# A change to a kernel

A Trainium2 kernel in raw Bass. Each change is traced through the code before it is run; then its result is given, and at the end why.

## The inputs

From the reference program:

~~~python
D_MODEL = 1024
BATCH = 1
SEQ = 256
DEPTH = 2
N_A_LAYERS = DEPTH // 2
N_B_LAYERS = DEPTH - N_A_LAYERS
CONV_WIDTH = 3
FFN_HIDDEN = -(-8 * D_MODEL // (3 * 256)) * 256
N_HEADS = 16
N_KV_GROUPS = 4
HEADS_PER_GROUP = N_HEADS // N_KV_GROUPS
HEAD_DIM = 64
L_CMP = 32
D_CMP = 16
L_SLC = 64
N_SEL = 16
WINDOW = 512
CMP_HIDDEN = 256
Q_BLOCK = 64
N_KV_SETS = 6
RMS_EPS = 1e-5
NEG_INF = -1e30
FORCE_BONUS = 1e4
DEPTH_2 = 1
ATTN_WIDTH = D_MODEL // 2
ATTN_HEAD_DIM = 64
N_ATTN_HEADS = ATTN_WIDTH // ATTN_HEAD_DIM
MLSTM_WIDTH = D_MODEL - ATTN_WIDTH
N_MLSTM_HEADS = 4
MLSTM_HEAD_DIM = MLSTM_WIDTH // N_MLSTM_HEADS
MLSTM_CHUNK = 64
CONV_WIDTH_2 = 4
DILATED_PATTERNS = ((128, 1), (512, 4), (2048, 16))
ATTN_BLOCK = 128
ATTN_SCALE = ATTN_HEAD_DIM ** -0.5
D_FF = ((8 * D_MODEL // 3 + 255) // 256) * 256
N_MOD = 6
RMS_EPS_2 = 1e-6
IN_COLS = sum(IN_SPLITS)
_drawn_inputs = setup_inputs
def setup_inputs(seed=0):
    out = dict(first_inputs(seed))
    for name, value in second_inputs(seed + 1).items():
        if name != "x":
            out[name + "_2"] = value
    return out
def setup_inputs(seed=0):
    import zlib
    import numpy as np
    out = dict(_drawn_inputs(seed))
    spreads = {}
    factors = {'kv_norm': 7.14,
     'cmp_pe_k': 8.0,
     'cmp_pe_v': 8.0,
     'b_norm': 8.0,
     'f_norm': 2.959,
     'g_mix_2': 4.337,
     'b_conv_2': 64.0,
     'b_igate_2': 200.0,
     'q_norm_g_2': 8.0,
     'k_norm_g_2': 8.0,
     'mlstm_norm_g_2': 19.65,
     'g_ffn_2': 4.078}
    for name, (base, spread) in spreads.items():
        noise = np.random.default_rng([zlib.crc32(name.encode()), seed]).standard_normal(out[name].shape)
        drawn = base * np.exp(spread * noise) if base else spread * noise
        out[name] = __import__('jax').numpy.asarray(drawn.astype(out[name].dtype))
    for name, factor in factors.items():
        out[name] = (out[name] * factor).astype(out[name].dtype)
    return out
~~~

## The kernel

This version passes the check below. Parts that the changes do not touch are left out, as marked.

~~~python
from contextlib import ExitStack
import concourse.bass as bass
from concourse import mybir
F32 = mybir.dt.float32
F32R = mybir.dt.float32r
ALU = mybir.AluOpType
ACT = mybir.ActivationFunctionType
AX_X = mybir.AxisListType.X
P = 128
T = 256
TT = T // P
D = 1024
KT = D // P
FFN = 2816
FT = FFN // P
NH, NG = 16, 4
HD = 64
NH2 = 8
# ... lines 19 to 32 left out
KV = F0 + FT
QG = KV + 6
WO = QG + 4
# ... lines 36 to 66 left out
def layer_kernel(nc, t, out, last_stage=7):
    ctx = ExitStack()
    def sb(name, shape, dt=F32, on=ctx):
        return on.enter_context(nc.sbuf_tensor(name, shape, dt))
# ... lines 71 to 76 left out
    opa_hi = sb("opa_hi", [P, KT, T], F32R)
    opa_lo = sb("opa_lo", [P, KT, T], F32R)
# ... lines 79 to 82 left out
    rstd = sb("rstd", [P, T])
    ident = sb("ident", [P, P])
    ones = sb("ones", [P, P])
# ... lines 86 to 89 left out
    mod = sb("mod", [P, 48])
# ... lines 91 to 105 left out
    gates = sb("gates", [P, TT, 48])
# ... lines 107 to 111 left out
    cmp_bias = sb("cmp_bias", [P, TT, NH, 16], on=over_c)
    over_c.close()
    comb = sb("comb", [16, 2, T])
    any_vis = sb("any_vis", [P, TT])
# ... lines 116 to 118 left out
    sel4 = sb("sel4", [NM, NM, P])
    small = sb("small", [P, 64])
    cfac = sb("cfac", [P, TT, NH])
    over = ExitStack()
    ada_acc = sb("ada_acc", [P, 6 * D], on=over)
# ... lines 124 to 129 stand in the diff
    v_m = sb("v_m", [P, TT, 512], on=over)
    og_s = sb("og_s", [P, NM, T], on=over)
    a_col = sb("a_col", [P, TT, NM], on=over)
    sb("pad_a", [P, 8192 - 7168 - 8], on=over)
    ctx.push(over)
    over_b = ExitStack()
    opb_hi = sb("opb_hi", [P, KT, T], F32R, on=over_b)
    opb_lo = sb("opb_lo", [P, KT, T], F32R, on=over_b)
    d_raw = sb("d_raw", [P, 2, 2, D], on=over_b)
    d_hi = sb("d_hi", [P, 2, D], F32R, on=over_b)
# ... lines 140 to 148 stand in the diff
    x_cmp = sb("x_cmp", [P, 2, NG, 288], on=over_x)
    over_x.close()
    e_odd = sb("e_odd", [P, 2, 768], on=over_b)
    c_tmp = sb("c_tmp", [P, 2 * T], on=over_b)
    sb("pad_x", [P, 2 * NG * 288 - 2 * 768 - 2 * T], on=over_b)
    over_x = ExitStack()
    b_cmp = sb("b_cmp", [P, 16, NG, 16], on=over_x)
    over_x.close()
    bias_h = sb("bias_h", [P, 2, 384], on=over_b)
    sb("pad_h", [P, 1024 - 768], on=over_b)
# ... lines 159 to 161 left out
    w2_k = sb("w2_k", [P, 2, 2, HD], on=over_b)
    w2_v = sb("w2_v", [P, 2, HD], on=over_b)
    over_b.close()
    over_b = ExitStack()
# ... lines 166 to 180 left out
    ps = ctx.enter_context(nc.psum_tensor("ps", [P, 8, 512], F32))
# ... lines 182 to 192 left out
    g_done, g_evac = sem("g_done"), sem("g_evac")
    d_done, tail_done = sem("d_done"), sem("tail_done")
    opa_hi_made, opa_made = sem("opa_hi_made"), sem("opa_made")
    opb_hi_made, opb_made = sem("opb_hi_made"), sem("opb_made")
    csil_made = sem("csil_made")
    ada_added, ada_summed, mod_made = sem("ada_added"), sem("ada_summed"), sem("mod_made")
# ... lines 199 to 203 left out
    gu_made, gate_scaled, k_copied, r_turned = sem("gu_made"), sem("gate_scaled"), sem("k_copied"), sem("r_turned")
# ... lines 205 to 208 left out
    kc_done, kc_made = sem("kc_done"), sem("kc_made")
    gate_done, gate_exp, gate_turned, gates_made = (sem("gate_done"), sem("gate_exp"), sem("gate_turned"),
                                                    sem("gates_made"))
    cs_done, cs_shift, cs_exp, cs_made = sem("cs_done"), sem("cs_shift"), sem("cs_exp"), sem("cs_made")
    pct_done, pct_made = sem("pct_done"), sem("pct_made")
    bias_made = sem("bias_made")
    scored, shifted, exp_made, scaled = sem("scored"), sem("shifted"), sem("exp_made"), sem("scaled")
    pt_done, pt_copied, pv_done = sem("pt_done"), sem("pt_copied"), sem("pv_done")
# ... lines 217 to 226 left out
    dve_own = sem("dve_own")
# ... lines 228 to 231 left out
    def halves(ap):
        return ap.rearrange("p k (two n) -> p k two n", two=2)
    def pair(bank, n=T):
        return ps[:, bank, 0:2 * n].rearrange("p (a n) -> p a n", a=2)
# ... lines 236 to 242 stand in the diff
        return g_raw[:, slot, :, :].rearrange("p k n -> p (k n)").rearrange("p (l n) -> p l n", l=16)
    def par_col(name, i=0, n=1):
        return par[:, ROWS[name] + i:ROWS[name] + i + n]
    def raw_step(g):
        c = CHUNK_OF[g]
        return raw_cols(c % 2, g % 2, CHUNKS[c][0] == "pair")
    def raw_cols(slot, half, paired):
        if paired:
            return halves(g_raw[:, slot, :, :])[:, :, :, half * P:(half + 1) * P]
        return g_raw[:, slot, :, half * 256:(half + 1) * 256]
    def part_view(parts, g, paired):
        return halves(parts[:, g % 2, :, :]) if paired else parts[:, g % 2, :, :]
    def mod_col(i):
        return mod[:, i:i + 1]
    q_t = ybuf
    r_next = gu[:, 0, 0, :]
    r_sq = gu[:, 0, 1, :]
    pct = gu[:, 0, :, :]
# ... lines 261 to 269 stand in the diff
    def norm_index(n):
        return n if n < 5 else n - 1
    def e_of(h):
        return (e_even if h // 2 % 2 else e_odd)[:, h % 2, :]
    SOFTMAX = ((1, 0, 0, 256), (1, 1, 256, 256), (0, 0, 512, 128), (0, 1, 640, 128))
    PT_NSA = 3 * NH // 2
    def c4(ap):
        return ap.rearrange("p (x n) -> p x n", n=16)
    A_FILL = {"n0": 0, "n1": 1, "n2": 2, "attn": 3, "n5": 4, "mix": 5, "n6": 6}
    B_FILL = {"b": 4, "n3": 12}
    def piece_ready(eng, n, j):
        if n == 0:
            eng.wait_ge(x_loaded[j // 2], 16)
        elif n in (1, 3, 6):
            eng.wait_ge(g_evac, evacs({1: AO, 3: WO, 6: MO}[n] + j))
# ... lines 285 to 302 left out
        for first, n, w in ((BG, 4, t["a_w_in"][0]), (AO, 4, t["a_w_out"][0]), (KV, 6, t["w_kv"]),
                            (QG, 4, t["b_w_qg"][0]), (WO, 4, t["b_w_o"][0]),
                            (MX, 14, t["w_in_2"][0]), (MO, 4, t["w_out_2"][0])):
# ... lines 306 to 426 left out
        for a, lo, w in ((1, 0, 256), (0, 256, 128)):
# ... lines 428 to 450 left out
        for lo, w in ((0, 256), (256, 128)):
# ... lines 452 to 493 left out
    def _(act):
        def split_g(g):
            if g >= glimit:
                return
            c = CHUNK_OF[g]
            act.wait_ge(g_loaded[c % 2], 32 * (c // 2 + 1))
            if g >= 2:
                act.wait_ge(g_done, g - 1)
            paired = CHUNKS[c][0] == "pair"
            act.activation(part_view(g_hi, g, paired), raw_step(g), ACT.Copy).then_inc(g_hi_made, 1)
        def gained_hi(n, j, buf, signal, gain, first=0):
# ... lines 505 to 590 left out
        for h, made in ((0, first_hi), (1, g_hi_made)):
            ks = slice(4 * h, 4 * h + 4)
            act.wait_ge(first_loaded[h], 32)
            act.activation(part_view(g_hi, 0, True)[:, ks], raw_step(0)[:, ks], ACT.Copy).then_inc(made, 1)
# ... lines 595 to 601 left out
        for i in range(8):
            act.wait_ge(g_done, CV + i + 1)
            if i >= 2:
                act.wait_ge(g_evac, i - 1)
            act.activation(gu[:, i % 2, 0, :], ps[:, gbank(CV + i), 0:T], ACT.Copy).then_inc(c_copied, 1)
            if i >= 1:
                split_g(CV + i + 2)
        act.activation(csil[:, :], par_col("c_2", 0, 8), ACT.Silu).then_inc(csil_made, 1)
        act.wait_ge(side_loaded, 64)
        act.activation(qg_hi[:, :, :], qg_raw[:, :, :], ACT.Copy).then_inc(side_hi, 1)
        act.activation(if_hi[:, :, 0:NM], if_raw[:, :, 0:NM], ACT.Copy)
        act.activation(if_hi[:, :, 32:36], if_raw[:, :, NM:2 * NM], ACT.Copy).then_inc(side_hi, 1)
        for s in range(4):
            split_g(BG + s + 2)
            act.wait_ge(g_evac, BG + s + 1)
            act.activation(opb_hi[:, 2 * s:2 * s + 2, :], ybuf[:, 2 * s:2 * s + 2, :], ACT.Copy).then_inc(opb_hi_made, 1)
# ... lines 618 to 620 left out
        if last_stage >= 3:
# ... lines 622 to 630 left out
            def pad_copies(s):
                act.wait_ge(g_evac, evacs(KV + s))
                act.wait_ge(pad_made, 2)
                tiles = kv_tiles(s)
                x = x_cmp[:, s, :, :].rearrange("p (t two) n -> p t two n", two=2)
                act.activation(x[0:HD, :, 0, 0:T], tiles[0:HD], ACT.Copy)
                act.activation(x[HD:P, :, 0, 0:T - 1], tiles[0:HD, :, 1:T], ACT.Copy).then_inc(kv_copied, 1)
            def key_copies(s):
                act.wait_ge(g_evac, evacs(KV + s))
                tiles = kv_tiles(s)
                k = k_dup[:, (s - 2) // 2, :, :].rearrange("p (t two) n -> p t two n", two=2)
                act.activation(k[0:HD, :, 0, :], tiles[0:HD], ACT.Copy)
                act.activation(k[HD:P, :, 0, :], tiles[0:HD], ACT.Copy).then_inc(kv_copied, 1)
# ... lines 644 to 652 left out
            split_g(QG)
            split_g(QG + 1)
            act.wait_ge(cmp_hid_done, 2)
            for a in range(2):
                src = ps[:, 1, a * 64:(a + 1) * 64].rearrange("p (g n) -> p g n", g=NG)
                act.activation(vrep[:, a, :].rearrange("p (g h n) -> p g h n", g=NG, h=4),
                               src.unsqueeze(2).to_broadcast([P, NG, 4, 16]), ACT.Silu).then_inc(cmp_hid_silu, 1)
            act.wait_ge(gate_scaled, 1)
# ... lines 661 to 667 stand in the diff
                for a, b, lo, w in SOFTMAX:
                    x = e_of(h)[:, lo:lo + w]
                    i = 4 * e + 2 * a + b
                    last = act.activation(x, x, ACT.Exp, bias=nmax[:, j % 2, i:i + 1], scale=-1.0,
                                          accum_out=zsum[:, j % 2, i:i + 1])
# ... lines 673 to 683 stand in the diff
                if 1 <= j < NH // 2 + 1:
                    for q in range(3):
# ... lines 686 to 698 stand in the diff
        if last_stage >= 5:
            for j in range(4):
                squares(4, j)
            act.wait_ge(ms_made, 1)
            act.activation(r_next, r_next, ACT.Sqrt, scale=1.0 / D).then_inc(rms_made, 1)
            act.activation(rstd[:, :], rstd[:, :], ACT.Sqrt).then_inc(rms_made, 1)
            hi_of_y([(opa_hi, opa_hi_made, Y_BASE[5], 0)])
            def evac_values(s):
# ... lines 707 to 709 left out
                act.activation(v[:, :, n * T:(n + 1) * T], pair(gbank(MX + s)), ACT.Copy).then_inc(act_evac, 1)
            def evac_conv(s):
# ... lines 712 to 715 left out
                act.activation(zpad[:, :, 4:T + 4], pair(gbank(MX + s)), ACT.Copy).then_inc(act_evac, 1)
            def tap_conv(s):
                act.wait_ge(act_evac, s - 3)
                for a in range(2):
                    i = 2 * ((s - 5) // 2) + a
                    act.activation(qk_m[:, i, :], zpad[:, a, 1:T + 1], ACT.Identity, scale=par_col("w_conv_2", i),
                                   bias=par_col("b_conv_2", i)).then_inc(conv_tapped, 1)
# ... lines 723 to 726 left out
            def head_squares(s):
                b = MX_COLS[s]
                act.wait_ge(g_evac, evacs(MX + s))
# ... lines 730 to 735 left out
            def head_root(s):
# ... lines 737 to 739 left out
                act.activation(y, y, ACT.Exp, scale=-0.5).then_inc(qk_root, 1)
            def dil_exps(p):
                for e in range(2):
                    act.wait_ge(shifted, NH + 2 * p + e + 1)
# ... lines 744 to 747 left out
            def dil_copies(p):
                act.wait_ge(pt_done, PT_NSA + 2 * p + 1)
                if p >= 1:
                    act.wait_ge(pv_done, NH + 2 * p)
                act.activation(pt_dil[:, 0:512], ps[:, 2, :], ACT.Copy).then_inc(pt_copied, 1)
                act.wait_ge(pt_done, PT_NSA + 2 * p + 2)
                act.activation(pt_dil[:, 512:768], ps[:, 3, 0:T], ACT.Copy).then_inc(pt_copied, 1)
            def dil_out(p):
                act.wait_ge(pv_done, NH + 2 * p + 2)
                act.activation(dil_hi[:, p, :], ps[:, 3, T:2 * T], ACT.Copy).then_inc(opa_hi_made, 1)
# ... lines 758 to 861 left out
    def _(dve):
        links = [0]
        def own(ins):
            links[0] += 1
            ins.then_inc(dve_own, 1)
            dve.wait_ge(dve_own, links[0])
        def split_g(g):
            if g >= glimit:
                return
            paired = CHUNKS[CHUNK_OF[g]][0] == "pair"
            dve.wait_ge(g_hi_made, g + 1)
            dve.tensor_tensor(part_view(g_lo, g, paired), raw_step(g), part_view(g_hi, g, paired).bitcast(F32),
                              ALU.subtract).then_inc(g_lo_made, 1)
        def add_squares(n, pieces=(1, 2, 3)):
            for j in pieces:
                dve.wait_ge(sq_made, 4 * norm_index(n) + j + 1)
                ins = dve.tensor_tensor(ybuf[:, 0:2, :], ybuf[:, 0:2, :], ybuf[:, 2 * j:2 * j + 2, :], ALU.add)
# ... lines 879 to 882 left out
        def norm_parts(scale, fills):
            for hi, lo, hi_signal, hi0, lo_signal, gain, bias in fills:
# ... lines 885 to 889 left out
                for k in range(KT):
# ... lines 891 to 894 left out
                    if bias is None:
                        ins = dve.tensor_tensor(lo[:, k, :], ybuf[:, k, :], h, ALU.subtract)
                    else:
                        ins = dve.scalar_tensor_tensor(out=lo[:, k, :], in0=ybuf[:, k, :], scalar=mod_col(bias + k),
                                                       in1=h, op0=ALU.add, op1=ALU.subtract)
                    ins.then_inc(lo_signal, 1)
        def gained_lo(j, hi, lo, hi_signal, hi0, lo_signal, gain, first=0):
            for k in (2 * j, 2 * j + 1):
                dve.wait_ge(hi_signal, hi0 + k + 1)
                dve.scalar_tensor_tensor(out=lo[:, k, :], in0=xres[:, k, :], scalar=par_col(gain, first + k),
                                         in1=hi[:, k, :].bitcast(F32), op0=ALU.mult,
                                         op1=ALU.subtract).then_inc(lo_signal, 1)
# ... lines 907 to 911 left out
        def split_d(dslot, slot, n, j):
            dve.wait_ge(d_hi_made, n)
            dve.tensor_tensor(d_lo[:, dslot, :], d_raw[:, slot, j, :], d_hi[:, dslot, :].bitcast(F32),
                              ALU.subtract).then_inc(d_lo_made, 1)
        def ada_pair(f, i, q):
            m0 = 24 * f + q
            dve.wait_ge(ada_loaded[q % 2], i * 32 + 16 * (m0 // 2 + 1))
            acc = ada_acc[:, bass.ds(i * 512 + 3072 * f, 512)]
            for half in range(2):
                k, raw = 2 * q + half, ada_raw[:, q % 2, half, :]
                if k == 0:
                    ins = dve.tensor_scalar(acc, raw, csil[:, 0:1], None, ALU.mult)
                else:
                    dve.wait_ge(ada_added, i * 8 + 48 * f + k)
                    ins = dve.scalar_tensor_tensor(out=acc, in0=raw, scalar=csil[:, k:k + 1], in1=acc,
# ... lines 927 to 935 stand in the diff
        def ffn(f, norm, fill=None, gain=None, bias=None, follow=None):
            g0, d0, c0, dc0 = FFNS[f], FT * f, CHUNK_OF[FFNS[f]], FT // 2 * f
            def step(i, r, tail=False, ahead=False, first=False):
                s4 = i * 4
                g, u = gu[:, r % 2, 0, :], gu[:, r % 2, 1, :]
                if f < 2:
                    dve.wait_ge(g_done, s4 + (g0 + r + 1))
                    dve.tensor_tensor(gu[:, r % 2, :, :], pair(gbank(g0 + r)),
                                      rstd[:, :].unsqueeze(1).to_broadcast([P, 2, T]), ALU.mult).then_inc(gu_made, 1)
# ... lines 945 to 950 left out
                if not tail and not ahead:
                    c = c0 + (r + 2) // 2
                    dve.wait_ge(g_hi_made, s4 + (g0 + r + 3))
                    dve.tensor_tensor(part_view(g_lo, g0 + r, True), raw_cols(c % 2, r % 2, True),
                                      part_view(g_hi, g0 + r, True).bitcast(F32), ALU.subtract).then_inc(g_lo_made, 1)
                dve.wait_ge(hid_hi_made, s4 + (d0 + r + 1))
                dve.tensor_tensor(hid_lo[:, r % 2, :], u, hid_hi[:, r % 2, :].bitcast(F32),
                                  ALU.subtract).then_inc(hid_lo_made, 1)
# ... lines 959 to 979 left out
            if f == 1:
                dve.wait_ge(mod_made, 1)
# ... lines 982 to 990 left out
            for j in range(4):
# ... lines 992 to 995 left out
                if f < 2:
                    x = xres[:, 2 * j:2 * j + 2, :]
                    dve.tensor_tensor(x, pair(j), x, ALU.add).then_inc(res_added, 1)
# ... lines 999 to 1001 left out
                for k in (2 * j, 2 * j + 1):
                    ins = dve.scalar_tensor_tensor(out=xres[:, k, :], in0=pair(j)[:, k % 2, :], scalar=mod_col(40 + k),
# ... lines 1004 to 1011 left out
        for h, hi, lo in ((0, first_hi, first_lo), (1, g_hi_made, g_lo_made)):
            ks = slice(4 * h, 4 * h + 4)
# ... lines 1014 to 1039 left out
        for i in range(2):
            c = slice(32 * i, 32 * i + NM)
            ins = dve.tensor_tensor(if_lo[:, :, c], if_raw[:, :, NM * i:NM * i + NM], if_hi[:, :, c].bitcast(F32),
# ... lines 1043 to 1073 left out
        if last_stage >= 3:
# ... lines 1075 to 1078 left out
            dve.memset(x_cmp[HD:P, :, :, 255:256], 0.0).then_inc(pad_made, 1)
# ... lines 1080 to 1083 left out
            def cmp_blocks(w):
                pe = par_col("cmp_pe_v" if w else "cmp_pe_k", 0, 16)
                for q in range(2):
                    x = x_cmp[:, w, :, 16 * q:16 * q + 256].rearrange("p g (n l two) -> p l g n two", l=8, two=2)
                    e = pe[:, 8 * q:8 * q + 8].unsqueeze(2).unsqueeze(3).to_broadcast([P, 8, NG, 16])
                    dve.tensor_tensor(b_cmp[:, 8 * q:8 * q + 8, :, :], x[:, :, :, :, 0], e, ALU.add).then_inc(b_cmp_made, 1)
            for s in range(6):
                g = KV + s
                dve.wait_ge(g_done, g + 1)
                tiles = pair(gbank(g))
# ... lines 1094 to 1100 left out
                else:
# ... lines 1102 to 1109 left out
                    else:
                        k = k_dup[:, (s - 2) // 2, :, :].rearrange("p (t two) n -> p t two n", two=2)
                        dve.tensor_copy(k[0:HD, :, 1, :], kv[HD:P])
                        dve.tensor_copy(k[HD:P, :, 1, :], kv[HD:P]).then_inc(k_copied, 1)
# ... lines 1114 to 1124 left out
                if s >= 4:
                    split_g(QG + s - 4)
                    ada_pair(0, 5, s - 2)
            def evac_q(s):
                g = QG + s
                dve.wait_ge(g_done, g + 1)
                evac(dve.scalar_tensor_tensor(out=q_t[:, 2 * s:2 * s + 2, :], in0=pair(gbank(g)), scalar=HD ** -0.5,
                                              in1=r_both, op0=ALU.mult, op1=ALU.mult), g)
# ... lines 1133 to 1143 stand in the diff
            dve.wait_ge(consts, c_block1)
# ... lines 1145 to 1159 stand in the diff
                f = fac[:, s, i0:i0 + 4]
                own(dve.reciprocal(f, zsum[:, s, i0:i0 + 4]))
                f4 = f.rearrange("p (a b) -> p a b", a=TT)
                own(dve.tensor_tensor(f4, f4, gates[:, :, 3 * h + 1:3 * h + 3], ALU.mult))
                for a, b, lo, w in SOFTMAX:
                    x = e_of(h)[:, lo:lo + w]
                    i = i0 + 2 * a + b
                    last = dve.tensor_scalar(x, x, fac[:, s, i:i + 1], None, ALU.mult)
                last.then_inc(scaled, 1)
            def shift(h):
                dve.wait_ge(scored, h + 1)
                dve.wait_ge(bias_made, h + 1)
                for a, b, lo, w in SOFTMAX:
                    i = 4 * (h % 2) + 2 * a + b
                    src = ps[:, 2 * (h % 2) + (1 - a), b * w:(b + 1) * w]
                    bias = bias_h[:, h % 2, 0:256] if a else bias_h[:, h % 2, 256:384]
# ... lines 1176 to 1214 stand in the diff
        if last_stage >= 5:
            total = gu[:, 1, :, :]
            for j in range(1, 4):
                dve.wait_ge(sq_made, 4 * 4 + j + 1)
                ins = dve.tensor_tensor(total, ybuf[:, 0:2, :] if j == 1 else total, ybuf[:, 2 * j:2 * j + 2, :], ALU.add)
                if j < 3:
                    own(ins)
# ... lines 1222 to 1226 left out
            dve.scalar_tensor_tensor(out=r_next, in0=rstd[:, :], scalar=1e-6 * D, in1=ps[:, 0, T:2 * T],
                                     op0=ALU.mult, op1=ALU.add).then_inc(ms_made, 1)
# ... lines 1229 to 1235 left out
            def scale_residual(s):
                for k in (2 * s, 2 * s + 1):
                    ins = dve.scalar_tensor_tensor(out=xres[:, k, :], in0=xres[:, k, :],
# ... lines 1239 to 1241 left out
            def scale_heads(s):
                dve.wait_ge(qk_root, s + (3 if s < 2 else 5))
                for k in (2 * MX_COLS[s], 2 * MX_COLS[s] + 1):
                    ins = dve.scalar_tensor_tensor(out=qk_a[:, k, :], in0=qk_a[:, k, :],
# ... lines 1246 to 1248 left out
            def gate_rows():
# ... lines 1250 to 1257 left out
                dve.tensor_tensor(rows[:, 6, :], rows[:, 2, :], rows[:, 4, :], ALU.add).then_inc(rows_made, 1)
            def dil_shift(p):
                dve.wait_ge(consts, c_dil)
                for e in range(2):
                    dve.wait_ge(scored, NH + 2 * p + e + 1)
# ... lines 1263 to 1267 left out
            def dil_normalize(p):
                for e in range(2):
                    dve.wait_ge(exp_made, NH + 2 * p + e + 1)
# ... lines 1271 to 1285 left out
            def conv(n):
                for w in (1, 2, 3):
                    for a in range(2):
# ... lines 1289 to 1293 left out
                        ins = dve.scalar_tensor_tensor(out=qk_m[:, i, :], in0=zpad[:, a, 1 + w:T + 1 + w],
# ... lines 1295 to 1365 left out
        if last_stage >= 6:
# ... lines 1367 to 1392 left out
            for m in range(NM):
                if m + 2 < NM:
                    mixed(m + 2)
                dve.wait_ge(opa_hi_made, 8 * A_FILL["mix"] + 5 + m)
                dve.tensor_tensor(opa_lo[:, 4 + m, :], mix[:, m, :], opa_hi[:, 4 + m, :].bitcast(F32),
                                  ALU.subtract).then_inc(opa_made, 1)
            for s in range(4):
                dve.wait_ge(g_done, MO + s + 1)
                for a in range(2):
                    k = 2 * s + a
                    ins = dve.scalar_tensor_tensor(out=xres[:, k, :], in0=pair(gbank(MO + s))[:, a, :],
# ... lines 1404 to 1413 left out
    def _(pe):
        def g_step(g, hi, lo, ready, tokens_out=False, waited=False, ks=range(KT), first_half=None):
            slot = g % 2
            b = gbank(g)
            if not waited and ks[0] == 0:
                pe.wait_ge(g_hi_made, g + 1)
                pe.wait_ge(g_lo_made, g + 1)
                if g >= 4:
                    g_free(g - 4)
            for k in ks:
                ready(k)
                if first_half is not None:
                    hi, lo = first_half if k < 4 else (opa_hi, opa_lo)
                for a in range(2):
                    for n, (w, x) in enumerate(((g_hi, hi), (g_hi, lo), (g_lo, hi))):
                        wt, xt = w[:, slot, k, :], x[:, k, :]
                        st = dict(start=(k == 0 and a == 0 and n == 0), stop=(k == KT - 1 and n == 2),
                                  skip_group_check=True)
                        if tokens_out:
                            mm = pe.matmul(pair(b)[:, a, :], xt[:, a * P:(a + 1) * P], wt, **st)
                        else:
                            mm = pe.matmul(pair(b)[:, a, :], wt[:, a * P:(a + 1) * P], xt, **st)
            if ks[-1] == KT - 1:
                mm.then_inc(g_done, 1)
        def g_free(g):
            for f, first in enumerate(FFNS):
                if first <= g < first + FT:
                    pe.wait_ge(hid_made, FT * f + g - first + 1)
# ... lines 1442 to 1445 left out
            pe.wait_ge(g_evac, evacs(g))
        def no_wait(k):
            pass
        def filled(signal, before, per=1):
            return lambda k: pe.wait_ge(signal, before + k // per + 1)
        def a_filled(fill):
            return filled(opa_made, 8 * A_FILL[fill])
        def sum_squares(n):
            pe.wait_ge(sq_added, norm_index(n) + 1)
            for k in (0, 1, 6, 7) if n == 6 else (0, 1):
                if k == 6:
                    pe.wait_ge(sq_made, 4 * norm_index(n) + 4)
                mm = pe.matmul(ps[:, 0, 0:T], ones[:, :], ybuf[:, k, :], start=(k == 0), stop=(k == (7 if n == 6 else 1)))
# ... lines 1459 to 1467 stand in the diff
            pe.wait_ge(consts, c_gain)
            for k in range(KT):
                if k % 2 == 0:
                    pe.wait_ge(sq_made, 4 * 4 + k // 2 + 1)
                pe.matmul(ps[:, 0, T:2 * T], gain_sq[:, k, :], ybuf[:, k, :], start=(k == 0), stop=(k == KT - 1),
                          skip_group_check=True)
            pe.wait_ge(sq_added, 5)
            for k in range(2):
                mm = pe.matmul(ps[:, 0, 0:T], ones[:, :], gu[:, 1, k, :], start=False, stop=(k == 1),
                               skip_group_check=True)
            mm.then_inc(ss_done, 1)
        def ffn(f, norm, hi, lo, ready):
# ... lines 1480 to 1483 left out
            g_step(g0 + 1, hi, lo, no_wait)
# ... lines 1485 to 1498 left out
            def both(i, r, s):
# ... lines 1500 to 1505 left out
                g_step(g0 + r + 2, hi, lo, no_wait, waited=True)
# ... lines 1507 to 1515 left out
        def first_ready(k):
# ... lines 1517 to 1522 left out
            pe.wait_ge(opa_made, k + 1)
        for s in range(8):
            g_step(CV + s, opa_hi, opa_lo, first_ready if s == 0 else no_wait, waited=s == 0)
            if s == 0:
                sum_squares(0)
        for s in range(4):
            g_step(BG + s, opa_hi, opa_lo, no_wait)
# ... lines 1530 to 1533 left out
        if last_stage >= 3:
# ... lines 1535 to 1543 left out
            for s in range(6):
                g_step(KV + s, opa_hi, opa_lo, a_filled("n2") if s == 0 else no_wait, tokens_out=s in (3, 5))
                if s == 1:
                    sum_squares(2)
                if s == 2:
                    pe.wait_ge(g_evac, evacs(KV))
                    for a in range(TT):
                        mm = pe.transpose(ps[:, 1, a * P:(a + 1) * P], rstd[:, a * P:(a + 1) * P], ident[:, :])
# ... lines 1552 to 1564 stand in the diff
                for a, w in ((1, 256), (0, 128)):
                    for e in range(2):
                        lo = HD * e
                        mm = pe.matmul(ps[:, 2 * e + (1 - a), 0:2 * w].rearrange("p (b n) -> p b n", b=2),
                                       q_t[lo:lo + HD, j, a * P:(a + 1) * P], k_dup[lo:lo + HD, :, j // 2, 0:w],
                                       start=True, stop=True)
                        if a == 0:
# ... lines 1572 to 1627 stand in the diff
                        for e in range(2):
                            pe.matmul(ps[HD * e:HD * e + HD, 7, s * P:T], v_tok[:, b, s, v:v + HD],
                                      pt_buf[:, (2 * e + b) * 384 + 256 * s:(2 * e + b) * 384 + 256 + 128 * s],
                                      start=(b == 0 and s == 0), stop=False, skip_group_check=True)
# ... lines 1632 to 1655 stand in the diff
            both_squares()
            pe.wait_ge(consts, c_comb)
            for a, lo, w in ((1, 0, 256), (0, 256, 128)):
                for i, r in ((0, 4), (1, 16)):
                    mm = pe.matmul(ps[:, 1, lo:lo + w], comb[0:r, i, a * P:(a + 1) * P], comb[0:r, i, 0:w],
                                   start=(i == 0), stop=(i == 1))
            mm.then_inc(comb_done, 1)
            ada_sum(1, 0, 20)
# ... lines 1664 to 1678 left out
            def dil_scores(p):
# ... lines 1680 to 1685 left out
                else:
                    pe.wait_ge(shifted, NH + 2 * p)
# ... lines 1688 to 1694 left out
            def dil_turn(p):
# ... lines 1696 to 1699 left out
                else:
                    pe.wait_ge(pt_copied, PT_NSA + 2 * p)
                    pe.wait_ge(opa_made, 8 * A_FILL["mix"] + p)
                for e in range(2):
                    pe.wait_ge(scaled, NH + 2 * p + e + 1)
                    x = e_dil[:, 2 * (p % 2) + e, :]
                    for n, lo in enumerate((256, 0, P)):
                        i = 3 * e + n
                        mm = pe.transpose(ps[:, 2 + i // 4, i % 4 * P:(i % 4 + 1) * P], x[:, lo:lo + P], ident[:, :])
                        if i in (3, 5):
                            mm.then_inc(pt_done, 1)
            def dil_values(p):
                pe.wait_ge(pt_copied, PT_NSA + 2 * p + 2)
# ... lines 1713 to 1849 left out
~~~

## The check

Each version is built for the chip and then run in the instruction-level simulator with its race detector on. The run must end, and the outputs must be finite and agree with the reference within bounds. A version can fail by a data race, a semaphore race, a deadlock, NaN or inf, wrong values, a read of memory that it has not written, or a refusal by the build. The simulator fills memory that was never written with NaN and refuses most reads of bytes that still belong to an earlier tile.

## Change 1, to the kernel above

~~~diff
--- before.py
+++ after.py
@@ -124,6 +124,11 @@
     ada_raw = sb("ada_raw", [P, 2, 2, 512], on=over)
     over.close()
     over = ExitStack()
+    sb("pad_e", [P, 3 * D], on=over)
+    e_even = sb("e_even", [P, 2, 768], on=over)
+    pt_buf = sb("pt_buf", [P, 1536], on=over)
+    over.close()
+    over = ExitStack()
     qk_a = sb("qk_a", [P, KT, T], on=over)
     v_a = sb("v_a", [P, TT, 512], on=over)
     qk_m = sb("qk_m", [P, KT, T], on=over)
@@ -140,9 +145,7 @@
     d_lo = sb("d_lo", [P, 2, D], F32R, on=over_b)
     over_b.close()
     over_b = ExitStack()
-    e_even = sb("e_even", [P, 2, 768], on=over_b)
-    pt_buf = sb("pt_buf", [P, 1536], on=over_b)
-    sb("pad_b", [P, 4096 - 3072], on=over_b)
+    sb("pad_b", [P, 4096], on=over_b)
     k_dup = sb("k_dup", [P, 2, NG, T], on=over_b)
     v_tok = sb("v_tok", [P, 2, TT, T], on=over_b)
     over_x = ExitStack()
@@ -236,7 +239,7 @@
     def evacs(g):
         return g + 1 - FT * sum(g >= f + FT for f in FFNS) - max(0, min(MO - MX_ACT, g + 1 - MX_ACT))
     def gbank(g):
-        return 4 + g % 4
+        return 6 if g in (QG + 2, QG + 3, WO) else 4 + g % 4
     def token_view(tile):
         return tile[:, :, :].rearrange("p k t -> p (k t)").rearrange("p (a d) -> p a d", a=TT)
     def w1_view(slot):
@@ -261,9 +264,11 @@
     gate_row = gu[0:48, 0, 0, :]
     vrep = gu[:, 1, :, :]
     r_col = small[:, 10:12]
-    ctmp = c_tmp[:, :]
+    def c_half(q):
+        return c_tmp[:, q * T:(q + 1) * T]
     blk16 = small[:, 0:8]
-    cmax = small[:, 16:48]
+    def c_max(q):
+        return small[:, 16 + 16 * q:32 + 16 * q]
     def kv_tiles(s):
         return gu[:, s % 4 // 2 if s >= 2 else s, :, :]
     q_gain = small[:, 8:9]
@@ -661,7 +666,6 @@
             act.activation(gate_row, gate_row, ACT.Exp, scale=-1.0).then_inc(gate_exp, 1)
             split_g(QG + 2)
             split_g(QG + 3)
-            split_g(WO)
             def exps(j, e):
                 h = 2 * j + e
                 act.wait_ge(shifted, h + 1)
@@ -673,11 +677,18 @@
                 last.then_inc(exp_made, 1)
             exps(0, 0)
             exps(0, 1)
-            act.wait_ge(cs_shift, 1)
-            act.activation(ctmp, ctmp, ACT.Exp).then_inc(cs_exp, 1)
+            def compressed_exp(q):
+                act.wait_ge(cs_shift, q + 1)
+                act.activation(c_half(q), c_half(q), ACT.Exp).then_inc(cs_exp, 1)
+            def compressed_copy(q):
+                act.wait_ge(pct_done, q + 1)
+                act.activation(pct[:, q, :], ps[:, 6 if q else 7, 0:T], ACT.Copy).then_inc(pct_made, 1)
+            compressed_exp(0)
             for j in range(1, NH // 2 + 2):
                 if j < NH // 2:
                     exps(j, 0)
+                if j == 5:
+                    compressed_exp(1)
                 if j >= 2:
                     act.wait_ge(pv_done, 2 * j - 2)
                     act.activation(opa_hi[:, j - 2, :], ps[:, 7, 0:T], ACT.Copy).then_inc(opa_hi_made, 1)
@@ -686,13 +697,17 @@
                         act.wait_ge(pt_done, 3 * j - 2 + q)
                         if q == 0 and j >= 2:
                             act.wait_ge(pv_done, 2 * j - 2)
-                        act.activation(pt_buf[:, 512 * q:512 * q + 512], ps[:, 4 + q, :], ACT.Copy).then_inc(pt_copied, 1)
+                        act.activation(pt_buf[:, 512 * q:512 * q + 512], ps[:, 4 + q % 2, :], ACT.Copy).then_inc(pt_copied, 1)
                 if j < NH // 2:
                     exps(j, 1)
                 if j == 1:
-                    act.wait_ge(pct_done, 1)
-                    act.activation(pct[:, :, :].rearrange("p a n -> p (a n)"), ps[:, 7, :], ACT.Copy).then_inc(pct_made, 1)
-            split_g(WO + 1)
+                    compressed_copy(0)
+                if j == 3:
+                    split_g(WO)
+                if j == 5:
+                    compressed_copy(1)
+                if j == 8:
+                    split_g(WO + 1)
             product_and_gained(WO, 3, opb_hi, opb_hi_made, "f_norm", 8)
         if last_stage >= 4:
             ffn(1)
@@ -927,9 +942,9 @@
                                                    op0=ALU.mult, op1=ALU.add)
                 ins.then_inc(ada_added, 1)
         def make_mod(half):
-            n, b = 24 * half, (1, 3)[half]
+            n, b, at = 24 * half, (7, 3)[half], (384, 0)[half]
             dve.wait_ge(ada_summed, half + 1)
-            own(dve.tensor_tensor(mod[:, n:n + 24], ps[:, b, n:n + 24], par_col("b_ada_2", n, 24), ALU.add))
+            own(dve.tensor_tensor(mod[:, n:n + 24], ps[:, b, at + n:at + n + 24], par_col("b_ada_2", n, 24), ALU.add))
             dve.scalar_tensor_tensor(out=gmod[:, 8 * half:8 * half + 8], in0=mod[:, n + 8:n + 16], scalar=1.0,
                                      in1=par_col("g_ffn_2" if half else "g_mix_2", 0, 8),
                                      op0=ALU.add, op1=ALU.mult).then_inc(mod_made, 1)
@@ -1133,11 +1148,11 @@
             evac_q(0)
             dve.wait_ge(kv_copied, 4)
             dve.wait_ge(gate_done, 1)
-            dve.tensor_tensor(gate_row, ps[0:48, 3, 0:T], rstd[0:48, :], ALU.mult).then_inc(gate_scaled, 1)
+            dve.tensor_tensor(gate_row, ps[0:48, 6, 0:T], rstd[0:48, :], ALU.mult).then_inc(gate_scaled, 1)
             split_g(QG + 2)
             evac_q(1)
             dve.wait_ge(gate_turned, 1)
-            own(dve.tensor_copy(gates[:, :, :], ps[:, 3, 256:352].rearrange("p (a n) -> p a n", a=TT)))
+            own(dve.tensor_copy(gates[:, :, :], ps[:, 6, 256:352].rearrange("p (a n) -> p a n", a=TT)))
             own(dve.tensor_scalar(gates[:, :, :], gates[:, :, :], 1.0, None, ALU.add))
             dve.reciprocal(gates[:, :, :], gates[:, :, :]).then_inc(gates_made, 1)
             dve.wait_ge(kc_done, 1)
@@ -1145,15 +1160,11 @@
             dve.wait_ge(kc_zeroed, 1)
             for b in range(2):
                 dve.tensor_copy(kc_blk[HD * b:HD * b + HD, :, b, :],
-                                ps[HD * b:HD * b + HD, 2, 0:64].rearrange("p (g n) -> p g n", g=NG)).then_inc(kc_made, 1)
+                                ps[HD * b:HD * b + HD, 7, 0:64].rearrange("p (g n) -> p g n", g=NG)).then_inc(kc_made, 1)
             for half in range(2):
-                v = ps[:, 2, HD * (1 + half):HD * (2 + half)].unsqueeze(1).to_broadcast([P, 8, HD])
+                v = ps[:, 7, HD * (1 + half):HD * (2 + half)].unsqueeze(1).to_broadcast([P, 8, HD])
                 dve.tensor_tensor(vc_blk[:, 8 * half:8 * half + 8, :], v, blk16.unsqueeze(2).to_broadcast([P, 8, HD]),
                                   ALU.mult).then_inc(kc_made, 1)
-            split_g(QG + 3)
-            make_mod(0)
-            evac_q(2)
-            split_g(WO)
             def normalize(h):
                 s, i0 = h // 2 % 2, 4 * (h % 2)
                 dve.wait_ge(exp_made, h + 1)
@@ -1176,39 +1187,59 @@
                     last = dve.tensor_tensor_reduce(e_of(h)[:, lo:lo + w], src, bias, -1.0, 3.0e38,
                                                     ALU.add, ALU.min, nmax[:, h // 2 % 2, i:i + 1])
                 last.then_inc(shifted, 1)
+            def compressed_shift(q):
+                x = c_half(q)
+                dve.wait_ge(cs_done, q + 1)
+                own(dve.tensor_tensor(x.rearrange("p (a h n) -> p a h n", a=TT, n=16),
+                                      ps[:, 6 if q else 4, 0:T].rearrange("p (a h n) -> p a h n", a=TT, n=16),
+                                      cmp_bias[:, :, NH2 * q:NH2 * q + NH2, :], ALU.add))
+                own(dve.tensor_reduce(c_max(q), c4(x), AX_X, ALU.max))
+                dve.tensor_tensor(c4(x), c4(x), c_max(q).unsqueeze(2).to_broadcast([P, 16, 16]),
+                                  ALU.subtract).then_inc(cs_shift, 1)
+            def compressed_factors(q):
+                x = c_half(q)
+                dve.wait_ge(cs_exp, q + 1)
+                own(dve.tensor_reduce(c_max(q), c4(x), AX_X, ALU.add))
+                own(dve.reciprocal(c_max(q), c_max(q)))
+                f = cfac[:, q, :]
+                f2 = f.rearrange("p (a h) -> p a h", a=TT)
+                gate0 = gates[:, :, :].rearrange("p a (h b) -> p a h b", b=3)[:, :, NH2 * q:NH2 * q + NH2, 0]
+                own(dve.tensor_tensor(f2, c_max(q).rearrange("p (a h) -> p a h", a=TT), gate0, ALU.mult))
+                own(dve.tensor_tensor(f2, f2, any_vis[:, :].unsqueeze(2).to_broadcast([P, TT, NH2]), ALU.mult))
+                dve.tensor_tensor(c4(x), c4(x), f.unsqueeze(2).to_broadcast([P, 16, 16]), ALU.mult).then_inc(cs_made, 1)
             shift(0)
             shift(1)
+            compressed_shift(0)
+            dve.wait_ge(gates_made, 1)
             normalize(0)
             normalize(1)
-            evac_q(3)
-            dve.wait_ge(cs_done, 1)
-            own(dve.tensor_tensor(ctmp, ps[:, 4, :], cmp_bias[:, :, :, :].rearrange("p a h n -> p (a h n)"), ALU.add))
-            own(dve.tensor_reduce(cmax, c4(ctmp), AX_X, ALU.max))
-            dve.tensor_tensor(c4(ctmp), c4(ctmp), cmax.unsqueeze(2).to_broadcast([P, 32, 16]),
-                              ALU.subtract).then_inc(cs_shift, 1)
             shift(2)
             shift(3)
-            dve.wait_ge(cs_exp, 1)
-            own(dve.tensor_reduce(cmax, c4(ctmp), AX_X, ALU.add))
-            own(dve.reciprocal(cmax, cmax))
-            dve.wait_ge(gates_made, 1)
-            gate0 = gates[:, :, :].rearrange("p a (h b) -> p a h b", b=3)[:, :, :, 0]
-            own(dve.tensor_tensor(cfac[:, :, :], cmax.rearrange("p (a h) -> p a h", a=TT), gate0, ALU.mult))
-            own(dve.tensor_tensor(cfac[:, :, :], cfac[:, :, :], any_vis[:, :].unsqueeze(2).to_broadcast([P, TT, NH]),
-                                  ALU.mult))
-            f = cfac[:, :, :].rearrange("p a h -> p (a h)")
-            dve.tensor_tensor(c4(ctmp), c4(ctmp), f.unsqueeze(2).to_broadcast([P, 32, 16]), ALU.mult).then_inc(cs_made, 1)
+            compressed_factors(0)
+            split_g(QG + 3)
             for j in range(2, NH // 2 + 2):
                 for e in range(2):
                     if j < NH // 2 + 1:
                         normalize(2 * j - 2 + e)
+                    if j == 4 and e == 0:
+                        evac_q(3)
                     if j < NH // 2:
                         shift(2 * j + e)
-                if j >= 2:
-                    dve.wait_ge(opa_hi_made, 8 * A_FILL["attn"] + j - 1)
-                    dve.tensor_tensor(opa_lo[:, j - 2, :], ps[:, 7, 0:T],
-                                      opa_hi[:, j - 2, :].bitcast(F32), ALU.subtract).then_inc(opa_made, 1)
-            split_g(WO + 1)
+                    if j == 2 and e == 0:
+                        evac_q(2)
+                    if j == 5 and e == 0:
+                        compressed_factors(1)
+                if j == 3:
+                    split_g(WO)
+                if j == 4:
+                    compressed_shift(1)
+                if j == 8:
+                    split_g(WO + 1)
+                dve.wait_ge(opa_hi_made, 8 * A_FILL["attn"] + j - 1)
+                if j == 7:
+                    make_mod(0)
+                dve.tensor_tensor(opa_lo[:, j - 2, :], ps[:, 7, 0:T],
+                                  opa_hi[:, j - 2, :].bitcast(F32), ALU.subtract).then_inc(opa_made, 1)
             add_product(WO, opb_hi, opb_lo, opb_hi_made, B_FILL["n3"], opb_made, "f_norm", 8)
         if last_stage >= 4:
             ffn(1, 3)
@@ -1459,9 +1490,9 @@
             mm.then_inc(ss_done, 1)
         def ada_sum(half, first=0, n=24):
             pe.wait_ge(ada_added, 48 * half + 2 * (first + n))
-            b = (1, 3)[half]
+            b, at = (7, 3)[half], (384, 0)[half]
             for c in range(24 * half + first, 24 * half + first + n):
-                mm = pe.matmul(ps[:, b, c:c + 1], ada_acc[:, c * P:(c + 1) * P], ones[:, 0:1], start=True, stop=True)
+                mm = pe.matmul(ps[:, b, at + c:at + c + 1], ada_acc[:, c * P:(c + 1) * P], ones[:, 0:1], start=True, stop=True)
             if first + n == 24:
                 mm.then_inc(ada_summed, 1)
         def both_squares():
@@ -1552,13 +1583,18 @@
                     mm.then_inc(r_turned, 1)
                 if s in (3, 5):
                     cmp_hidden((s - 3) // 2)
-            def compressed_scores(tiles):
-                for j in tiles:
+            def compressed_scores(q):
+                for j in range(4 * q, 4 * q + 4):
                     for a in range(TT):
-                        at = (a * NH + 2 * j) * 16
-                        mm = pe.matmul(ps[:, 4, at:at + 32], q_t[:, j, a * P:(a + 1) * P],
+                        at = (a * NH2 + 2 * (j - 4 * q)) * 16
+                        mm = pe.matmul(ps[:, 6 if q else 4, at:at + 32], q_t[:, j, a * P:(a + 1) * P],
                                        kc_blk[:, j // 2, :, :].rearrange("p b n -> p (b n)"), start=True, stop=True)
-                return mm
+                mm.then_inc(cs_done, 1)
+            def compressed_turn(q):
+                pe.wait_ge(cs_made, q + 1)
+                for a in range(TT):
+                    mm = pe.transpose(ps[:, 6 if q else 7, a * P:(a + 1) * P], c_half(q)[:, a * P:(a + 1) * P], ident[:, :])
+                mm.then_inc(pct_done, 1)
             def scores(j):
                 if j >= 1:
                     pe.wait_ge(shifted, 2 * j)
@@ -1572,56 +1608,68 @@
                             mm.then_inc(scored, 1)
             g_step(QG, opb_hi, opb_lo, filled(opb_made, B_FILL["b"]))
             pe.wait_ge(side_lo, 2)
+            pe.wait_ge(g_evac, evacs(KV + 4))
             for k in range(KT):
                 for n, (w, x) in enumerate(((qg_hi, opb_hi), (qg_hi, opb_lo), (qg_lo, opb_hi))):
-                    mm = pe.matmul(ps[0:48, 3, 0:T], w[:, k, :], x[:, k, :],
+                    mm = pe.matmul(ps[0:48, 6, 0:T], w[:, k, :], x[:, k, :],
                                    start=(k == 0 and n == 0), stop=(k == KT - 1 and n == 2))
             mm.then_inc(gate_done, 1)
             g_step(QG + 1, opb_hi, opb_lo, no_wait)
-            pe.wait_ge(gate_exp, 1)
-            for a in range(TT):
-                mm = pe.transpose(ps[:, 3, 256 + 48 * a:304 + 48 * a], gate_row[:, a * P:(a + 1) * P], ident[0:48, 0:48])
-            mm.then_inc(gate_turned, 1)
+            pe.wait_ge(g_evac, evacs(KV + 5))
             pe.wait_ge(cmp_hid_silu, 3)
             pe.wait_ge(w2_loaded, 48)
             for a in range(2):
-                pe.matmul(ps[:, 2, 0:64], w2_k[:, a, :, :].rearrange("p w n -> p (w n)"),
+                pe.matmul(ps[:, 7, 0:64], w2_k[:, a, :, :].rearrange("p w n -> p (w n)"),
                           hid_cmp[:, 0, a, :, :].rearrange("p g n -> p (g n)"), start=(a == 0), stop=(a == 1))
             for half in range(2):
                 for a in range(2):
-                    mm = pe.matmul(ps[:, 2, HD * (1 + half):HD * (2 + half)], vrep[:, a, half * P:(half + 1) * P],
+                    mm = pe.matmul(ps[:, 7, HD * (1 + half):HD * (2 + half)], vrep[:, a, half * P:(half + 1) * P],
                                    w2_v[:, a, :], start=(a == 0), stop=(a == 1))
             mm.then_inc(kc_done, 1)
-            ada_sum(0)
-            g_step(QG + 2, opb_hi, opb_lo, no_wait)
-            pe.wait_ge(kc_made, 2)
+            pe.wait_ge(gate_exp, 1)
+            for a in range(TT):
+                mm = pe.transpose(ps[:, 6, 256 + 48 * a:304 + 48 * a], gate_row[:, a * P:(a + 1) * P], ident[0:48, 0:48])
+            mm.then_inc(gate_turned, 1)
+            scores(0)
+            pe.wait_ge(kc_made, 4)
             pe.wait_ge(g_evac, evacs(QG + 1))
-            compressed_scores(range(4))
-            pe.wait_ge(kc_made, 4)
-            pe.wait_ge(gates_made, 1)
-            pe.wait_ge(mod_made, 1)
-            scores(0)
-            g_step(QG + 3, opb_hi, opb_lo, no_wait)
-            pe.wait_ge(g_evac, evacs(QG + 3))
-            compressed_scores(range(4, 8)).then_inc(cs_done, 1)
-            def turn(j):
-                for e in range(2):
-                    pe.wait_ge(scaled, 2 * j + e + 1)
-                    x = e_of(2 * j + e)
-                    for b in range(2):
-                        for n, lo in enumerate((512 + b * P, b * 256, b * 256 + P)):
-                            i = (2 * e + b) * 3 + n
-                            if i % 4 == 0 and j >= 1:
-                                pe.wait_ge(pt_copied, 3 * j - 2 + i // 4)
-                            mm = pe.transpose(ps[:, 4 + i // 4, i % 4 * P:(i % 4 + 1) * P], x[:, lo:lo + P], ident[:, :])
-                            if i % 4 == 3:
-                                mm.then_inc(pt_done, 1)
+            compressed_scores(0)
+            def query_units(first, n):
+                for u in range(first, first + n):
+                    s, k = QG + 2 + u // KT, u % KT
+                    if u == 0:
+                        pe.wait_ge(gates_made, 1)
+                    if u == KT:
+                        pe.wait_ge(g_evac, evacs(QG + 2))
+                    g_step(s, opb_hi, opb_lo, no_wait, ks=range(k, k + 1))
+            def out_units(s, first, n):
+                for k in range(first, first + n):
+                    if s == 0 and k == 0:
+                        pe.wait_ge(pct_made, 2)
+                    if s == 1 and k == 0:
+                        pe.wait_ge(pt_copied, PT_NSA)
+                    g_step(WO + s, opa_hi, opa_lo, a_filled("attn"), ks=range(k, k + 1))
+            query_units(0, 4)
+            def turn(j, e):
+                pe.wait_ge(scaled, 2 * j + e + 1)
+                x = e_of(2 * j + e)
+                for b in range(2):
+                    for n, lo in enumerate((512 + b * P, b * 256, b * 256 + P)):
+                        i = (2 * e + b) * 3 + n
+                        q = i // 4
+                        if i % 4 == 0 and (j >= 1 or q == 2):
+                            pe.wait_ge(pt_copied, 3 * j + 1 if q == 2 else 3 * j - q)
+                        mm = pe.transpose(ps[:, 4 + q % 2, i % 4 * P:(i % 4 + 1) * P], x[:, lo:lo + P], ident[:, :])
+                        if i % 4 == 3:
+                            mm.then_inc(pt_done, 1)
             def values(j):
+                if j in (0, 4):
+                    pe.wait_ge(pct_made, 1 + j // 4)
+                if j >= 1:
+                    pe.wait_ge(opa_made, 8 * A_FILL["attn"] + j)
+                if 2 <= j < 6:
+                    ada_sum(0, 6 * (j - 2), 6)
                 pe.wait_ge(pt_copied, 3 * j + 3)
-                if j == 0:
-                    pe.wait_ge(pct_made, 1)
-                else:
-                    pe.wait_ge(opa_made, 8 * A_FILL["attn"] + j)
                 v = HD * (j // 2)
                 for b in range(2):
                     for s in range(2):
@@ -1632,24 +1680,58 @@
                 for e in range(2):
                     pe.matmul(ps[HD * e:HD * e + HD, 7, 0:T], vc_blk[:, 2 * j + e, :], pct[:, j // 4, :],
                               start=False, stop=True, skip_group_check=True).then_inc(pv_done, 1)
-            for j in range(NH // 2 + 1):
-                if j + 1 < NH // 2:
-                    scores(j + 1)
-                if j == 0:
-                    pe.wait_ge(cs_shift, 1)
-                if j == 1:
-                    pe.wait_ge(cs_made, 1)
-                    for q in range(2):
-                        for a in range(TT):
-                            mm = pe.transpose(ps[:, 7, (2 * q + a) * P:(2 * q + a + 1) * P],
-                                              ctmp[:, a * T + q * P:a * T + (q + 1) * P], ident[:, :])
-                    mm.then_inc(pct_done, 1)
-                if j >= 1:
-                    values(j - 1)
-                if j < NH // 2:
-                    turn(j)
-            for s in range(4):
-                g_step(WO + s, opa_hi, opa_lo, a_filled("attn") if s == 0 else no_wait)
+            scores(1)
+            pe.wait_ge(cs_shift, 1)
+            query_units(4, 2)
+            turn(0, 0)
+            query_units(6, 1)
+            turn(0, 1)
+            query_units(7, 1)
+            scores(2)
+            compressed_turn(0)
+            query_units(8, 2)
+            values(0)
+            query_units(10, 1)
+            turn(1, 0)
+            query_units(11, 1)
+            turn(1, 1)
+            scores(3)
+            query_units(12, 2)
+            values(1)
+            query_units(14, 1)
+            turn(2, 0)
+            query_units(15, 1)
+            turn(2, 1)
+            pe.wait_ge(g_evac, evacs(QG + 2))
+            scores(4)
+            values(2)
+            turn(3, 0)
+            pe.wait_ge(g_evac, evacs(QG + 3))
+            compressed_scores(1)
+            turn(3, 1)
+            scores(5)
+            values(3)
+            turn(4, 0)
+            turn(4, 1)
+            compressed_turn(1)
+            for j in (5, 6):
+                scores(j + 1)
+                values(j - 1)
+                turn(j, 0)
+                turn(j, 1)
+            out_units(0, 0, 2)
+            values(6)
+            out_units(0, 2, 1)
+            turn(7, 0)
+            out_units(0, 3, 1)
+            turn(7, 1)
+            out_units(0, 4, 3)
+            values(7)
+            out_units(1, 0, 7)
+            out_units(0, 7, 1)
+            out_units(1, 7, 1)
+            for s in (2, 3):
+                g_step(WO + s, opa_hi, opa_lo, no_wait)
         if last_stage >= 4:
             ffn(1, 3, opb_hi, opb_lo, filled(opb_made, B_FILL["n3"]))
         if last_stage >= 5:
~~~

### Trace

1. The diff, hunk by hunk.
- `e_even` and `pt_buf` move to `over`, behind `pad_e` of 3*D. `pad_b` grows to 4096.
- `gbank`: QG+2, QG+3 and WO take bank 6.
- `ctmp` and `cmax` become `c_half(q)` (256 columns) and `c_max(q)` (16 columns).
- ACT: `split_g(WO)` and `split_g(WO + 1)` move into the loop, exp and copy of the compressed part are halved, and `pt_buf` copies read bank `4 + q % 2`.
- `make_mod` and `ada_sum` half 0: bank 7, column 384.
- Gate moves from bank 3 to 6, kc from bank 2 to 7.
- DVE: `compressed_shift` and `compressed_factors` per q; evac_q(2), evac_q(3), splits and `make_mod(0)` are interleaved.
- PE: query steps, output steps, turns, values and ada sums are interleaved by hand.

2. Space. The `over` stack has `ada_acc` at 0..6143 and `ada_raw` at 6144..8191. `e_even` is now 3072..4607 and `pt_buf` 4608..6143. Do they hit live ada data? `ada_acc[:, bass.ds(i * 512 + 3072 * f, 512)]` with f=0, i=5 ends at 3071. Half 1 belongs to f=1, whose sum comes after the attention. In `over_b` the old 1536+1536+1024 is 4096, so `k_dup` stays put. `opb_hi` and `opb_lo` take exactly those 4096 columns, so the later query steps find them intact.

3. Bank numbers. CV=0, BG=8, AO=12, F0=16, so KV=38, QG=44, WO=48. KV+4 uses bank 6 and KV+5 bank 7. Gate into bank 6 is preceded by `g_evac, evacs(KV + 4)`, kc into bank 7 by `evacs(KV + 5)`. QG is in 4 and QG+1 in 5. Gate transposes into bank 6 wait `gate_exp`, which follows the DVE read through `gate_scaled`.

4. Does `scores(0)` run before its operands exist? It reads q_t[:, 0] and k_dup. The earlier `gate_exp` wait leads to `gate_scaled`, issued by DVE after evac_q(0) and after `kv_copied, 4`. Banks 0 to 3: the bank 1 hidden data is consumed by `cmp_hid_silu, 3`. scores(2) needs evac_q(1), waited before `compressed_scores(0)`. scores(4) has `evacs(QG + 2)`; scores(6) follows `evacs(QG + 3)`.

5. Bank 6 onward. Unit 0 waits `gates_made`, so the gate reads are over. Unit 8 waits evac of QG+2. `compressed_scores(1)` waits evac of QG+3; DVE reads it, `cs_made` 2 admits `compressed_turn(1)`, ACT copies it, `pct_made` 2 admits WO. Then WO+2 (g=50) also uses bank 6, yet `g_free(46)` only asks for QG+2. What orders it behind WO's evacuation? Only `g_lo_made, 51`, produced in `add_product`, whose body is left out. In the printed parts DVE evacuates step s before splitting s+2 (evac_q(0), then `split_g(QG + 2)`). With that order the wait suffices; it stays open by the text.

6. Banks 4 and 5 in `turn`. q=0,1,2 map to 4,5,4. For j=0, bank 4 held compressed scores, released by `cs_shift, 1`; q=2 waits 1. For j=3: q=0 waits 9 (all of turn 2), q=1 waits 8 (its bank 5 copy), q=2 waits 10 (q=0 of this turn). For j=7: 21, 20, 22. WO+1 in bank 5 waits `PT_NSA` = 24. The waits in `turn` are exact, and the last one covers bank 5.

7. `pt_buf` reuse: ACT's q=0 copy at j waits `pv_done, 2 * j - 2`, so values(j-2) must precede turn(j-1, 1) on PE. The order values(0), turn(1), values(1), turn(2) up to values(6), turn(7) holds. The e buffers: shift(4) writes `e_odd` after scored 5, and scores(2) sits behind both turn(0) halves; scores(3) sits behind turn(1), scores(7) behind turn(5).

8. Bank 7. kc reads end with `kc_made, 4`; turn(0) of the compressed part is copied before values(0). `ada_sum` in values(2..5) writes 384 up to 407 after the `opa_made` wait, when neither reader is active. Its start clears bits for the bank, but no values group is open then. The PSUM page of the Trainium skill says that `first_mm` clears bits and leaves data, so the sums survive the values matmuls. `make_mod(0)` at j=7 runs after opa_hi 6 and before opa_lo[5]; values(6) waits on that lo, so PE stays out.

9. `ada_sum(0, 0, 6)` waits 12 although columns 4 and 5 of i=1 need 16. Is a partial sum read? All 48 adds were issued by DVE before `gate_scaled`, which PE has already observed through `gate_exp`. No early read.

10. Deadlock walk. First: DVE does shifts 0,1, compressed_shift(0), normalize 0,1, shifts 2,3, factors(0), split QG+3. PE unit 7 and scores(2) need shifted 4 only. DVE j=2: shift(4) then evac_q(2), QG+2 done at unit 7; unit 8 then passes. Middle, j=4: evac_q(3) needs unit 15, which PE reaches with scaled 5, available from j=3. compressed_shift(1) needs turn(3, 0), scaled 7, given at the start of j=4. j=5: factors(1) needs cs_exp 2; ACT issues it right after exps(5, 0), which needs shifted 11, already given. Last: DVE `split_g(WO + 1)` needs ACT after turn(7)'s copies, and PE issues turn(7, 1) before units that need opa_made 31. WO finishes before WO+1, so `g_done` stays in order. ACT `split_g(WO)` needs 47, satisfied. No cycle.

11. Shapes. c_half(q) is (a, 8 heads, 16); transposing each 128 block gives the old row layout of `pct[:, q, :]`. `cfac[:, q, :]` holds 16 values as (a, 8). `gates` heads 8q..8q+7 match. Same values.

12. Overlay of `cmp_bias`. `over_c.close()` is followed by `comb`, 2*256 = 512 columns, the size of `cmp_bias`, so they very likely share bytes. `compressed_shift(1)` now reads `cmp_bias` at j=4, far later. The wait before `comb` is written is left out; if it names `cs_shift` 1, that write races with that read, while a later wait would be safe. `r_both` is also defined in left-out lines; if it views `rstd`, the later evac_q reads stay valid.

13. Weighing: every printed chain closes. The riskiest new access is WO+2's write into bank 6 beside the evacuation of WO, closed only through `g_lo_made` and the unseen order in `add_product`; next is the late `cmp_bias` read. Either would be a data race. The careful waits elsewhere favour a pass as the forecast.

Verdict before the run: it passes the check (chance of passing: 68 in 100).

### Result

The version passed the check. It also gave the right result on a Trainium2 chip.

## Why change 1 passed

A near version failed with a data race:

~~~text
PsumBankConflict: PSUM bank conflict (core 0): DVE READ(ps) and the earlier PE WRITE(ps) both use PSUM bank 7, partitions 0-31, and nothing orders them: the earlier instruction is PE instruction #3143 and engine DVE is only synchronized with PE instructions through #3134.
Prior Instruction I-6059 :  PE Matmult out=[dt.float32@ps_set+3584:[[4096, 64], [1, 256]]] in=[dt.float32@gu_set+256:[[1024, 128], [1, 256]], dt.float32@vc_blk_set+640:[[1024, 128], [1, 64]]] start_tensor_calc=False stop_tensor_calc=True tile_size=(128, 64) tile_position=(0, 0)  update:S[pv_done]++1
[cut]
~~~

From that version to this one:

~~~diff
--- before.py
+++ after.py
@@ -1234,9 +1234,9 @@
                 if j == 4:
                     compressed_shift(1)
-                if j == 7:
-                    make_mod(0)
                 if j == 8:
                     split_g(WO + 1)
                 dve.wait_ge(opa_hi_made, 8 * A_FILL["attn"] + j - 1)
+                if j == 7:
+                    make_mod(0)
                 dve.tensor_tensor(opa_lo[:, j - 2, :], ps[:, 7, 0:T],
                                   opa_hi[:, j - 2, :].bitcast(F32), ALU.subtract).then_inc(opa_made, 1)
~~~

The place where the near version broke is bank 7 on the Vector engine at j = 7. `make_mod(0)` reads columns 384 to 407 of that bank, while the attention products use columns 0 to 255. Disjoint columns do not help: the PSUM page says a conflict is judged by bank and quadrant.

In this version `make_mod(0)` follows `dve.wait_ge(opa_hi_made, 8 * A_FILL["attn"] + j - 1)`, which is 30. That increment comes from ScalarE's copy into `opa_hi[:, 5, :]`, issued after `pv_done` reaches 12, so `values(5)` is complete and ScalarE's read is over. On the other side, `values(6)` waits for `opa_made` 30, which DVE raises only in the subtraction placed after `make_mod(0)`. TensorE is therefore kept out of bank 7 from both sides.

The near version ran `make_mod(0)` before the wait. Its message names the PE write at `ps_set+3584`, which is 7 × 512, with `vc_blk_set+640`. As 640 / 64 = 10, that is head 10, in `values(5)`. The DVE read is given only as `READ(ps)`; it is likely the one in `make_mod(0)`, since only that call moved. `ada_summed` proves the sums done, but not the `values(5)` matmuls that PE issues behind them.

The trace in hindsight. The forecast was right. Step 8 decided it: it places `make_mod(0)` "after opa_hi 6 and before opa_lo[5]" and sees that `values(6)` waits on that low part, which are both sides of the window. 

Step 5 left open what orders WO+2's writes in bank 6 behind WO's evacuation and leaned on the unseen body of `add_product`; step 12 left open the late `cmp_bias` read beside the write of `comb`. The race detector's pass settles both for this build. Step 9 also rests partly on left-out `ada_pair` calls. Step 13 ranked the bank 6 write as riskiest, while the near version's fault lay in the bank 7 read.

To carry over. When a result is parked in spare columns of a PSUM bank that another accumulation keeps using, check that its read sits after a wait proving the bank's latest matmuls complete and before the increment that admits the next ones; the semaphore of the parked result alone does not show this.
